# A change to a kernel

A Trainium2 kernel in raw Bass. Each change is traced through the code before it is run; then its result is given, and at the end why.

## The inputs

From the reference program:

~~~python
D_MODEL = 1024
BATCH = 1
SEQ = 512
DEPTH = 2
MEM_LEN = 256
ROPE_THETA = 10000.0
EPS = 1e-6
Q_BLOCK = 128
MAX_POS_OFFSET = 4096
DIFF_HEADS = 8
DIFF_HEAD_DIM = 64
DIFF_V_DIM = 2 * DIFF_HEAD_DIM
DIFF_QK_W = DIFF_HEADS * 2 * DIFF_HEAD_DIM
DIFF_V_W = DIFF_HEADS * DIFF_V_DIM
MLA_HEADS = 8
MLA_Q_LORA = 384
MLA_KV_LORA = 256
MLA_NOPE_DIM = 64
MLA_ROPE_DIM = 32
MLA_V_DIM = 64
MLA_QK_DIM = MLA_NOPE_DIM + MLA_ROPE_DIM
MLA_V_W = MLA_HEADS * MLA_V_DIM
CROSS_HEADS = 4
CROSS_HEAD_DIM = 128
CROSS_W = CROSS_HEADS * CROSS_HEAD_DIM
N_BRANCHES = 3
D_FF = 4 * D_MODEL
IN_SIZES = (DIFF_QK_W, DIFF_QK_W, DIFF_V_W, MLA_Q_LORA, MLA_KV_LORA + MLA_ROPE_DIM, CROSS_W, N_BRANCHES * D_MODEL)
IN_WIDTH = sum(IN_SIZES)
DEPTH_2 = 1
SSM_INNER = D_MODEL
SSM_HEAD_DIM = 64
SSM_HEADS = SSM_INNER // SSM_HEAD_DIM
SSM_GROUPS = 2
SSM_STATE = 128
SSM_CONV = 5
SSM_CHUNK = 128
SSM_CONV_DIM = SSM_INNER + 2 * SSM_GROUPS * SSM_STATE
RWKV_DIM = D_MODEL // 2
RWKV_HEAD_DIM = 64
def setup_inputs(seed=0):
    out = dict(first_inputs(seed))
    for name, value in second_inputs(seed + 1).items():
        if name != "x":
            out[name + "_2"] = value
    return out
def setup_inputs(seed=0):
    import zlib
    import numpy as np
    out = dict(_drawn_inputs(seed))
    spreads = {}
    factors = {'g_mix': 4.432,
     'b_gate': 8.0,
     'diff_q_gain': 8.0,
     'diff_k_gain': 7.803,
     'diff_lambda': 3.395,
     'diff_out_gain': 7.355,
     'mla_qa_gain': 8.0,
     'mla_kva_gain': 8.0,
     'mla_q_gain': 8.0,
     'mla_k_gain': 8.0,
     'mem_gain': 8.0,
     'cross_q_gain': 8.0,
     'cross_k_gain': 8.0,
     'g_mlp': 2.686,
     'ssm_conv_b_2': 14.863,
     'ssm_d_2': 46.119,
     'ssm_norm_w_2': 17.463,
     'rwkv_w_up_2': 3.852,
     'rwkv_a0_2': 4.105,
     'rwkv_a_up_2': 6.58,
     'rwkv_k_k_2': 183.653,
     'rwkv_k_a_2': 3.062,
     'rwkv_ln_w_2': 35.291,
     'rwkv_ln_b_2': 64.0,
     'hgrn_norm_w_2': 32.038,
     'ssm_dt_bias_2': 22.16,
     'ssm_a_log_2': 23.888,
     'rwkv_r_k_2': 7.155,
     'norm2_w_2': 8.0}
    for name, (base, spread) in spreads.items():
        noise = np.random.default_rng([zlib.crc32(name.encode()), seed]).standard_normal(out[name].shape)
        drawn = base * np.exp(spread * noise) if base else spread * noise
        out[name] = __import__('jax').numpy.asarray(drawn.astype(out[name].dtype))
    for name, factor in factors.items():
        out[name] = (out[name] * factor).astype(out[name].dtype)
    return out
~~~

## The kernel

This version passes the check below. Parts that the changes do not touch are left out, as marked.

~~~python
import math
import numpy as np
import concourse.bass as bass
from concourse import mybir
F32 = mybir.dt.float32
F32R = mybir.dt.float32r
I32 = mybir.dt.int32
U32 = mybir.dt.uint32
ALU = mybir.AluOpType
ACT = mybir.ActivationFunctionType
AX = mybir.AxisListType
P = 128
# ... lines 13 to 15 left out
KD = D // P
NT = S // P
# ... lines 18 to 35 left out
RC = 64
# ... lines 37 to 61 left out
class Lane:
    def __init__(self, c, name, engine):
        self.c, self.name, self.e = c, name, engine
        self.told, self.seen, self.end = {}, {}, None
# ... lines 66 to 86 left out
        self.end = (sem, value)
        return sem, 1
    def step(self):
        self.told["step"] = self.told.get("step", 0) + 1
        self.end = (self.c.semaphore(f"{self.name}_step"), self.told["step"])
# ... lines 92 to 99 left out
def all_at(name):
    return [("pe at", name), ("act at", name), ("dve at", name)]
class Chip:
# ... lines 103 to 118 left out
        self.turns = dict.fromkeys(self.rings, 0)
        self.slots = {}
        self.stream = Stream(self)
    def semaphore(self, name):
# ... lines 123 to 170 left out
class Plan:
    def __init__(self):
        self.origin, self.now, self.entries = 0, 0, []
    def begin(self):
        self.origin, self.now = self.origin + self.now, 0
# ... lines 176 to 179 left out
    def at(self, stage, times, later=0):
        times = [self.origin + time for time in times]
        self.entries.append((times, stage, later if isinstance(later, list) else [later] * len(times)))
    def beside(self, stage, start, end, later=0):
        self.at(stage, (start + 0.5 + i * (end - start) / stage.n for i in range(stage.n)), later)
    def alone(self, stage):
        self.beside(stage, self.now - 0.9, self.now - 0.8)
# ... lines 187 to 197 left out
    def __init__(self, c, name):
        self.c, self.name = c, name
# ... lines 200 to 204 left out
    def act(self):
        return self.stamp(self.c.ac)
    def dve(self):
        return self.stamp(self.c.ve)
class Stream:
    def __init__(self, c):
        self.c = c
        self.loads, self.units, self.issued = [], [], 0
        self.at = {"act": 0, "dve": 0}
        self.next, self.holder = 0, [None] * BLOCKS
# ... lines 215 to 220 left out
        before = [self.holder[b] for b in mine if self.holder[b] is not None]
        self.loads.append((src, k, n, self.next * 1024, max(before, default=-1)))
        self.next = (self.next + blocks) % BLOCKS
        first = len(self.units)
# ... lines 225 to 228 left out
    def features(self, src):
        k, n, units = src.shape[0] // P, src.shape[1], []
        each = min(n, 1024 // (k * P) * P)
        for at in range(0, n, each):
# ... lines 233 to 241 left out
        _, k, n, at, _ = self.loads[load]
# ... lines 243 to 276 left out
class Tokens(Stage):
    def __init__(self, c, tag, xT, chunks, src, sink, ready=(), tiles=NT, ring="gemm", together=NT, tile_ready=lambda t: ()):
        self.c, self.tag, self.xT, self.chunks, self.sink, self.ready, self.tiles = c, tag, xT, chunks, sink, ready, tiles
        self.ring, self.cols, self.tile_ready = ring, src.shape[1], tile_ready
# ... lines 281 to 288 left out
    def pe(self):
# ... lines 290 to 294 left out
        for n, u, t, first, final in self.steps():
# ... lines 296 to 308 left out
            for j in range(part):
                k = k0[u] + j
                last = k == self.chunks - 1
# ... lines 312 to 322 left out
    def ahead(self, n, u):
        last = self.units[-1]
# ... lines 325 to 331 left out
    def sp(self):
        for n, u, t, first, final in self.steps():
            if first and (n == len(self.passes) - 1 or u == self.units[0]):
                self.c.stream.sp(u)
            if final:
                self.sink.sp(t)
# ... lines 338 to 354 stand in the diff
class Sink:
    def act(self, f, key, got):
        pass
    def dve(self, f, key, got):
        pass
    def sp(self, f):
        pass
class Features(Stage):
    def __init__(self, c, tag, xT, chunks, src, sink, ready=(), first=0, ring="gemm", late=None):
        self.ring = ring
# ... lines 365 to 372 left out
    def steps(self):
        for cols, each, ready in self.parts:
            for f, u in self.units:
                for k in range(0, self.chunks, each):
                    final = k + each == self.chunks
# ... lines 378 to 381 left out
        for f, u, cols, ready, chunks, first, final, done in self.steps():
# ... lines 383 to 396 left out
        for f, u, _, _, _, first, _, done in self.steps():
# ... lines 398 to 403 left out
        for f, u, _, _, _, first, _, done in self.steps():
# ... lines 405 to 410 left out
        for f, u, _, _, _, first, _, done in self.steps():
# ... lines 412 to 417 left out
    def __init__(self, c, dst, free=(), by="both"):
        self.c, self.dst, self.free, self.by = c, dst, free, by
# ... lines 420 to 437 left out
    def __init__(self, c, dst, after):
        self.c, self.dst, self.after = c, dst, after
    def dve(self, t, key, got):
        ve, dst = self.c.ve, self.dst(t)
        ve.wait_ge("filled", *key)
        ve.wait_all(self.after(t))
        ve.e.tensor_tensor(dst, dst, got, ALU.add).then_inc(*ve.frees(*key))
# ... lines 445 to 447 left out
    def __init__(self, c, tag, n, src, out, ready=(), free=(), scale=None, pair=False, ring="work",
                 by="both"):
        self.c, self.tag, self.n, self.src, self.out = c, tag, n, src, out
        self.ready, self.free, self.scale, self.pair, self.ring, self.by = ready, free, scale, pair, ring, by
# ... lines 452 to 461 left out
        at = 0
# ... lines 463 to 503 left out
    def act(self):
        for j in range(self.n):
            self.act_one(j)
            yield
    def dve(self):
        for j in range(self.n):
            self.dve_one(j)
            yield
    def done(self):
        return [("emptied", self.tag, j) for j in range(self.n)]
class Root:
    def __init__(self, c, tag, sums, n, eps=EPS, bank=None, halves=None):
        self.c, self.tag, self.sums, self.n, self.eps, self.bank, self.halves = c, tag, sums, n, eps, bank, halves
# ... lines 517 to 542 left out
class Norm(Stage):
    def __init__(self, c, tag, x, x_ready, gain, gain_ready, xT, xn, sums, free, tiles=NT, ring="work", squared=False, eps=EPS):
        self.c, self.tag, self.x, self.x_ready = c, tag, x, x_ready
        self.xn, self.sums, self.free, self.tiles = xn, sums, free, tiles
        self.squared = squared
        self.root = Root(c, tag, sums[:, 0:tiles], D, eps)
        self.turn = Turn(c, tag, KD, lambda k: [xn[:, t, k * P:(k + 1) * P] for t in range(tiles)],
                         lambda k: tuple(part[k][:, 0:tiles * P] for part in xT),
                         ready=[("row_normed", tag, t) for t in range(tiles)], free=[*free, *gain_ready],
                         scale=lambda k: gain[:, k:k + 1], pair=True, ring=ring)
# ... lines 553 to 557 left out
    def act(self):
# ... lines 559 to 561 left out
        for t in [] if self.squared else range(self.tiles):
            ac.wait_all(self.x_ready(t))
# ... lines 564 to 574 left out
    def dve(self):
# ... lines 576 to 579 left out
        for t in range(0, self.tiles, 2):
            ve.wait_all(self.x_ready(t))
            ve.e.tensor_scalar(self.xn[:, t, :], self.x[:, t, :], self.sums[:, t:t + 1], None,
                               ALU.mult).then_inc(*ve.tell("row_normed_dve", self.tag, t))
            self.c.values[("row_normed", self.tag, t)] = ve.end
        yield
# ... lines 586 to 595 stand in the diff
    IN_PAIRS = [(kind, t) for n in (0, 2) for kind, t in (("first", n), ("second", n), ("first", n + 1), ("second", n + 1), ("turn", n), ("turn", n + 1))]
    n = len(ORDER)
    def __init__(self, c, tag, x_ready, gain, gain_in, dumps, xg, free, cells_free, store=None, ring="work", pairs=False):
        self.order, self.together = (self.IN_PAIRS, 2) if pairs else (self.ORDER, 1)
        self.c, self.tag, self.x_ready, self.gain, self.gain_in = c, tag, x_ready, gain, gain_in
        self.dumps, self.xg, self.free, self.cells_free, self.store, self.ring = dumps, xg, free, cells_free, store, ring
        self.sums = [c.tile_sums[:, h * NT:(h + 1) * NT] for h in range(2)]
        self.roots = {t: Root(c, f"{tag} {t}", self.sums[0][:, t:t + self.together], D, halves=[x[:, t:t + self.together] for x in self.sums])
                      for t in range(0, NT, self.together)}
    def halves(self, x):
# ... lines 606 to 610 left out
    def sp(self):
        for kind, t in self.order:
            if kind == "second" and self.store:
                for h in range(2):
                    self.c.sp.wait_all(self.x_ready(t, h))
                name = f"x_stored {t}"
                self.c.sp.e.dma_start(self.store(t), self.c.x[:, t, :]).then_inc(*self.c.sp.tell(name, self.tag, by=16))
# ... lines 618 to 620 left out
        for kind, t in self.order:
# ... lines 622 to 630 left out
    def act(self):
        c, ac = self.c, self.c.ac
        ac.wait_all(self.cells_free)
        for kind, t in self.order:
            if kind != "turn":
                h = ("first", "second").index(kind)
                ac.wait_all(self.x_ready(t, h))
# ... lines 638 to 647 left out
    def dve(self):
        c, ve = self.c, self.c.ve
        ve.wait_all(self.cells_free)
        for kind, t in self.order:
            if kind != "turn":
                h = ("first", "second").index(kind)
                x, gain, xg = (self.halves(y)[h] for y in (c.x[:, t, :], self.gain, self.xg[:, t, :]))
                ve.wait_all(self.gain_in)
                ve.wait_all(self.x_ready(t, h))
                ve.e.tensor_tensor(xg, x, gain, ALU.mult).then_inc(*ve.tell("gained", self.tag, t, h))
                if kind == "second" and t % self.together == self.together - 1:
# ... lines 659 to 662 left out
                    for j in some:
                        for g in range(2):
                            xg = self.halves(self.xg[:, j, :])[g]
                            ve.wait_ge("gained", self.tag, j, g)
                            ve.e.tensor_scalar(xg, xg, self.sums[0][:, j:j + 1], None, ALU.mult).then_inc(*ve.tell("scaled", self.tag, j, g))
# ... lines 668 to 674 left out
    def done(self, t=None):
        return [("emptied", self.tag, j, g) for j in (range(NT) if t is None else (t,)) for g in range(2)]
# ... lines 677 to 679 left out
class FinalNorm(Stage):
    n = NT
    def __init__(self, c, x_ready, gain, gain_in, dumps, out):
        self.c, self.x_ready, self.gain, self.gain_in, self.dumps, self.out = c, x_ready, gain, gain_in, dumps, out
        self.sums = [c.tile_sums[:, h * NT:(h + 1) * NT] for h in range(2)]
        self.roots = [Root(c, f"final {t}", self.sums[0][:, t:t + 1], D, halves=[x[:, t:t + 1] for x in self.sums]) for t in range(NT)]
    def act(self):
        c, ac = self.c, self.c.ac
        for t in range(NT):
            for h in range(2):
                ac.wait_all(self.x_ready(t, h))
# ... lines 691 to 695 left out
    def dve(self):
        c, ve = self.c, self.c.ve
        ve.wait_all(self.gain_in)
        for t in range(NT):
            ve.wait_ge("final_squares", t, 1)
            self.roots[t].dve()
            for h in range(2):
                ve.wait_all(self.x_ready(t, h))
            ve.e.scalar_tensor_tensor(c.x[:, t, :], c.x[:, t, :], self.sums[0][:, t:t + 1], self.gain, ALU.mult, ALU.mult).then_inc(*ve.tell("final", t))
            yield
    def sp(self):
        sp = self.c.sp
        for t in range(NT):
            sp.wait_ge("final", t)
# ... lines 710 to 712 left out
    def __init__(self, c, tag, x, heads, dim, sums, ready, free, angles=None, before=None):
        self.c, self.tag, self.x, self.heads, self.dim, self.ready, self.free = c, tag, x, heads, dim, ready, free
        self.angles, self.before = angles, before
# ... lines 716 to 770 left out
    def done(self):
        return [("rotated" if self.angles else "head_normed", self.tag, t) for t in range(self.tiles)]
# ... lines 773 to 783 left out
    def __init__(self, c, tag, src, dst, angles, ready, free):
        self.c, self.tag, self.src, self.dst, self.angles, self.ready, self.free = c, tag, src, dst, angles, ready, free
# ... lines 786 to 793 left out
    def done(self):
        return [("shared_key", self.tag, NT - 1)]
class LatentNorm(Stage):
    def __init__(self, c, tag, x, width, sums, ready, free):
        self.c, self.tag, self.x, self.width, self.sums, self.ready, self.free = c, tag, x, width, sums, ready, free
        self.root = Root(c, tag, sums, width)
        self.n = 2 * NT + 1
# ... lines 801 to 823 left out
    def done(self):
        return [("latent_normed", self.tag, t) for t in range(NT)]
class Attention(Stage):
    def __init__(self, c, tag, units, out, ready, free):
        self.c, self.tag, self.units, self.out, self.ready, self.free = c, tag, units, out, ready, free
        self.n = len(units) + 4
# ... lines 830 to 909 left out
    def done(self):
        return [("emptied", self.tag, "values", m) for m in range(max(0, len(self.units) - 4), len(self.units))]
class DifferenceAttention(Stage):
    def __init__(self, c, tag, units, out, minus_lambda, ready, free):
        self.c, self.tag, self.units, self.out, self.minus_lambda, self.ready, self.free = c, tag, units, out, minus_lambda, ready, free
        self.n = len(units) + 4
# ... lines 916 to 1009 left out
    def done(self):
        return [("emptied", self.tag, "values", m) for m in range(max(0, len(self.units) - 4), len(self.units))]
class GateSink(Sink):
    def __init__(self, c, tag, half_bias, left, free):
        self.c, self.tag, self.half_bias, self.left, self.free = c, tag, half_bias, left, free
# ... lines 1015 to 1025 left out
    def dve(self, f, key, got):
        pass
class MergeSink(Sink):
    def __init__(self, c, tag, gate_tag, merged, adds, tanh, free):
        self.c, self.tag, self.gate_tag, self.merged, self.adds, self.tanh, self.free = c, tag, gate_tag, merged, adds, tanh, free
    def act(self, f, key, got):
        pass
# ... lines 1033 to 1044 left out
            ve.e.tensor_tensor(dst, dst, g, ALU.add).then_inc(*ve.tell("merged", self.tag, f))
# ... lines 1046 to 1060 left out
    def act(self):
        for job in self.jobs:
            yield from job.act()
    def dve(self):
        for job in self.jobs:
            yield from job.dve()
    def done(self):
        return [self.left(f) for f in range(KD)]
class MergedSplit(Stage):
    n = KD
    def __init__(self, c, tag, merged, parts, scale, ready, free):
        self.c, self.tag, self.merged, self.parts, self.scale, self.ready, self.free = c, tag, merged, parts, scale, ready, free
# ... lines 1073 to 1089 left out
    def __init__(self, c, tag, uT, free, gate_free):
        self.c, self.tag, self.uT, self.free, self.gate_free = c, tag, uT, free, gate_free
# ... lines 1092 to 1109 left out
class AddProduct:
    def __init__(self, c, tag, parts, chunks, w, ready, x_before, tile_by_tile=False):
        self.jobs = [Tokens(c, f"{tag} {h}", parts, chunks, w[:, h * 512:(h + 1) * 512],
                            AddOut(c, lambda t, h=h: c.x[:, t, h * 512:(h + 1) * 512], lambda t, h=h: x_before(t, h)), ready=ready,
                            together=1 if tile_by_tile and h else NT)
                     for h in range(2)]
    def x_marks(self, t, h):
# ... lines 1117 to 1121 left out
        before, left = x_before, {0: free, 1: free}
# ... lines 1123 to 1133 left out
        self.x_marks = before
# ... lines 1135 to 1137 left out
    def act(self):
        for job in self.jobs:
            yield from job.act()
    def dve(self):
        for job in self.jobs:
            yield from job.dve()
class KeyValueSink(Sink):
    def __init__(self, c, kh, vh, free):
        self.c, self.kh, self.vh, self.free = c, kh, vh, free
# ... lines 1147 to 1153 left out
    def dve(self, t, key, got):
        pass
class Load(Stage):
    n = 1
    def __init__(self, c, tag, pairs, ready, small=False):
        self.c, self.tag, self.pairs, self.ready, self.small = c, tag, pairs, ready, small
# ... lines 1160 to 1170 left out
class Tables(Stage):
# ... lines 1172 to 1186 left out
    def dve(self):
# ... lines 1188 to 1191 left out
        for n, (name, freq, w, out, shift) in enumerate(self.waves):
            ang, turns = (x[:, 0:NT * w].rearrange("p (t d) -> p t d", t=NT) for x in c.probs[0:2])
# ... lines 1194 to 1198 left out
            ve.e.tensor_scalar(turns, ang, 1.0 / (2 * math.pi), shift, ALU.mult, ALU.add).then_inc(*ve.step())
            ve.settle()
            ve.e.tensor_scalar(turns, turns, 12582912.0, None, ALU.add).then_inc(*ve.step())
            ve.settle()
            ve.e.tensor_scalar(turns, turns, 12582912.0, None, ALU.subtract).then_inc(*ve.step())
            ve.settle()
            ve.e.scalar_tensor_tensor(out, turns, -parts[0], ang, ALU.mult, ALU.add).then_inc(*ve.step())
            for part in parts[1:]:
                ve.settle()
                ve.e.scalar_tensor_tensor(out, turns, -part, out, ALU.mult, ALU.add).then_inc(*ve.step())
# ... lines 1209 to 1219 left out
class Gains(Stage):
    n = 2
    def __init__(self, c, l, layer, ready):
        self.c, self.l, self.layer, self.ready = c, l, layer, ready
# ... lines 1224 to 1229 left out
    def dve(self):
# ... lines 1231 to 1240 left out
        for name, scale in (("diff_out_gain", 1.0 - lam_init), ("b_gate", 0.5), ("mla_q_gain", MQK ** -0.5), ("cross_q_gain", CD ** -0.5)):
            gain = layer.G[name]
            ve.e.tensor_scalar(gain, gain, scale, None, ALU.mult).then_inc(*ve.step())
# ... lines 1244 to 1258 left out
    first = c.places["S"][0]
    return c.wide_cells(first, 2), [c.cell(first + 2), c.cell(first + 4)]
class Layer1:
    def __init__(self, c, l, plan, start, x_marks, hT_free, norm_times):
# ... lines 1263 to 1265 left out
        at = 0
# ... lines 1267 to 1282 left out
        first = at
# ... lines 1284 to 1290 left out
        G = self.G
# ... lines 1292 to 1297 left out
        P_ = plan
# ... lines 1299 to 1304 left out
        if l == 0:
            tables = Tables(c, ((self.cos_d, self.sin_d), (self.cos_r, self.sin_r)), [("in", "positions")])
# ... lines 1307 to 1315 left out
        def section(name, dst, col, n, free, ring="gemm 2"):
            return Tokens(c, tag(name), c.hT, KD, w[:, col:col + n], CopyOut(c, lambda t: dst[t][:, 0:n], free, by="act"),
                          ring=ring, together=2, tile_ready=norm.done)
        def turn(name, x, n, dim, out, ready, free, scale=None, tiles=NT, pair=False):
            return Turn(c, tag(name), n, lambda h: [x[t][:, h * dim:(h + 1) * dim] for t in range(tiles)], out,
                        ready=ready, free=free, scale=scale, pair=pair, ring="turn", by="act")
        pair_out = lambda parts: (lambda h: tuple(part[h] for part in parts))
        cq, ckv = plain(X[0:4]), plain(X[4:8])
# ... lines 1324 to 1330 stand in the diff
        cq_norm = LatentNorm(c, tag("cq norm"), lambda t: cq[t][:, 0:MQ], MQ, sums(NT), cq_job.done, start)
        P_.beside(cq_norm, 19, 28, 0.5)
        cqT, ckvT = two_parts(M[0:3], M[3:6]), two_parts(M[6:8], S[0:2])
# ... lines 1334 to 1344 left out
                        tiles=NM, ring="turn")
# ... lines 1346 to 1351 left out
        def prep(name, j, x, job, free):
# ... lines 1353 to 1411 left out
        norms, turns = [], []
        qhT, khT = plain(B), plain(E)
        free = kk_norm.done()
        for name, x, before, jobs, xT, gain, xT_free in (("qh", qh, query_part, qb_jobs, qhT, "mla_q_gain", attnA.done()),
                                                         ("kh", kh, key_part, kvb_jobs, khT, "mla_k_gain", attnA.done())):
# ... lines 1417 to 1450 left out
        merged = plain(C)
# ... lines 1452 to 1466 left out
        oA_norm, oA_turn = out_half(0, oA, attnA, kB_norm.done(), [*mla.done(), *turns[3].done()])
# ... lines 1468 to 1481 left out
        xo_turn = turn("xo turn", xo, 4, P, pair_out(xo4), cross.done(), mla_out.done(), pair=True)
        P_.beside(xo_turn, 284.5, 292)
        cross_out = GatedBranch(c, tag("cross out"), xo4, 4, xo_turn.done(), gates(2), bias(2), i["w_cross_o"][l], merged, True, diff_out.done())
# ... lines 1485 to 1488 left out
        split = MergedSplit(c, tag("merged"), merged, parts, 0.5, lambda k: [cross_out.done()[k]], diff_out.done())
        P_.at(split, (P_.now - 48 + 16 * (k // 2) + 2 * (k % 2) + 9.7 for k in range(KD)))
        out = AddProduct(c, tag("out"), parts, KD, i["w_out"][l], lambda k: [("merged_low", tag("merged"), k)], lambda t, h: [("in", tag("x"))], True)
        P_.products(*out.jobs)
        mlp_gain = Load(c, tag("g_mlp"), [(norm_cells[0], i["g_mlp"][l].partition_broadcast(P))], xo_turn.done())
# ... lines 1494 to 1500 stand in the diff
            return [Features(c, group_tag, c.hT, KD, i["w_mlp1"][l][:, (8 * g + f) * P:(8 * g + f + 2) * P], sink, ready=ready, first=f,
                             late=None if g or f else mlp_norm) for f in range(0, n, 2)]
        mlp = Mlp(c, tag("mlp"), FF1 // P, hidden, i["w_mlp2"][l], out.x_marks, (two_parts(E, C), two_parts(M, B)),
                  [*cross_out.done(), ("filled", tag("out 1"), NT - 1), *[("merged_low", tag("merged"), k) for k in range(KD)]])
        P_.products(*mlp.jobs)
        P_.at(Stamp(c, f"{l} end"), (P_.now - 0.45,))
        self.x_marks, self.hT_free = mlp.x_marks, [("filled", tag(f"mlp {FF1 // D - 1}"), KD - 1)]
# ... lines 1508 to 1510 left out
        i, small, at = c.i, c.small, 0
# ... lines 1512 to 1531 left out
        first, self.v = at, {}
# ... lines 1533 to 1592 left out
class Staging:
    def __init__(self, c, cells, free):
        self.c, self.cells, self.free, self.slots, self.order = c, cells, free, {}, []
# ... lines 1596 to 1603 left out
    def store(self, dst, *key):
# ... lines 1605 to 1610 left out
    def __init__(self, c, tag, tiles, staging, dst, how):
        self.c, self.tag, self.staging, self.dst, self.how = c, tag, staging, dst, how
        for f in tiles:
            staging.take(tag, f)
# ... lines 1615 to 1635 left out
    def __init__(self, c, tag, pairs, ready):
        self.c, self.tag, self.pairs, self.ready = c, tag, pairs, ready
# ... lines 1638 to 1644 left out
class HeadRoots:
    def __init__(self, c, tag, squares, squared, heads, ones, sums, turned, n, eps, ring, free, chosen, fetched):
        self.c, self.tag, self.squares, self.squared, self.heads, self.ones = c, tag, squares, squared, heads, ones
        self.sums, self.turned, self.ring, self.free, self.chosen, self.fetched = sums, turned, ring, free, chosen, fetched
        self.root = Root(c, tag, sums, n, eps, bank=(tag, "sums"))
        self.all = 4 * heads
# ... lines 1651 to 1679 left out
    def spread(self, f):
        return self.c.slots[(self.tag, "spread", f)]
# ... lines 1682 to 1697 left out
        self.c, self.k, self.bT, self.cT, self.free = c, k, bT, cT, free
# ... lines 1699 to 1701 left out
        self.turn = Turn(c, "conv turn", 10, lambda f: [self.dst(f)[:, t * P:(t + 1) * P] for t in range(NT)],
                         lambda f: xs[:, :, f * P:(f + 1) * P] if f < 8 else b[:, :, f % 2, :], free=free)
# ... lines 1704 to 1756 left out
    def done(self):
        return [*self.turn.done(), ("conv_done", 10), ("conv_done", 11)]
class ConvolutionTurn(Stage):
    def __init__(self, conv):
        self.conv, self.n = conv, 10
# ... lines 1762 to 1768 left out
    def __init__(self, conv):
        self.conv = conv
    def act(self):
        self.conv.act_tanh(11)
        self.conv.turn.act_one(9)
        yield
    def dve(self):
        self.conv.dve_product(11)
        self.conv.turn.dve_one(9)
        yield
class DtOut(Sink):
    def __init__(self, c, dst, bias, free):
        self.c, self.dst, self.bias, self.free = c, dst, bias, free
    def dve(self, t, key, got):
        ve = self.c.ve
        ve.wait_ge("filled", *key)
        ve.wait_all(self.free)
        ve.e.tensor_tensor(self.dst(t), got, self.bias, ALU.add).then_inc(*ve.frees(*key))
class StateSpace(Stage):
# ... lines 1788 to 1863 left out
    def order(self, d, n):
# ... lines 1865 to 2014 left out
    def act(self):
        yield
        for n in range(NT):
            yield from rounds(self.chunk_act(0, n), self.chunk_act(1, n))
        self.c.ac.stamp("ssm scan")
# ... lines 2020 to 2028 left out
    def __init__(self, ssm):
        self.pe, self.act, self.dve = ssm.steps_pe, ssm.steps_act, ssm.steps_dve
class ShiftOut(Sink):
    def __init__(self, c, k, staging, dst, free):
        self.c, self.k, self.staging, self.dst, self.free = c, k, staging, dst, free
        self.pad = [x[:, 0:S + 2] for x in c.temps]
        for f in range(14):
            staging.take("shift", f)
# ... lines 2037 to 2060 left out
class DeltaRule(Stage):
    CHUNKS = S // RC
    SHARED = {"low": ("low, w", 0, False), "w": ("low, w", 1, True), "bu": ("bu, rb", 0, False), "rb": ("bu, rb", 1, True),
# ... lines 2064 to 2338 left out
class DeltaPrep(Stage):
    n = 12
    def __init__(self, c, k, rule, low, a_up, w_up, squares, more, mask, turned, chosen, fetched, free):
        self.c, self.k, self.rule, self.low, self.a_up, self.w_up, self.mask = c, k, rule, low, a_up, w_up, mask
        self.squares, self.more, self.fetched, self.free = squares, more, fetched, free
        self.roots = HeadRoots(c, "key length", squares, lambda f: [("key_squares", f)], 2, k.block64[:, ::RC], c.sums[:, 32:64], turned, 1, 1e-12,
                               "scans", free, chosen, fetched)
# ... lines 2346 to 2390 left out
    def dve(self):
        c, ve, k, rule = self.c, self.c.ve, self.k, self.rule
# ... lines 2393 to 2425 left out
class DeltaNorm(Stage):
    n = 12
    def __init__(self, c, k, rule, gd, gu, t0, t1, turned, chosen, parts, fetched, free):
        self.c, self.k, self.rule, self.gd, self.gu, self.t0, self.t1, self.parts = c, k, rule, gd, gu, t0, t1, parts
        self.fetched, self.free = fetched, free
        self.roots = HeadRoots(c, "head variance", t1, lambda f: [("head_squares2", f)], 2, k.block64[:, ::RC], c.sums[:, 32:64], turned, RC, LN_EPS,
                               "scans", free, chosen, fetched)
    def pe(self):
        c, pe, rule = self.c, self.c.pe, self.rule
# ... lines 2435 to 2458 left out
    def act(self):
        c, ac, rule = self.c, self.c.ac, self.rule
# ... lines 2461 to 2475 left out
    def dve(self):
        c, ve, k, rule = self.c, self.c.ve, self.k, self.rule
# ... lines 2478 to 2515 left out
class GatedRecurrence(Stage):
# ... lines 2517 to 2537 left out
    def level(self, n):
        d, lev = self.levels[n]
        size = 1 << lev
        late, early = (1, 0) if d == 0 else (0, 1)
# ... lines 2542 to 2556 left out
    def scores_pool(self):
# ... lines 2558 to 2560 left out
        for n in range(len(self.levels)):
            d, lev, size, e_, late, early = self.level(n)
# ... lines 2563 to 2587 left out
    def scores_dve(self):
# ... lines 2589 to 2613 left out
        def score(n):
            d, lev, size, e_, late, early = self.level(n)
# ... lines 2616 to 2636 left out
    def order(self, d, n):
# ... lines 2638 to 2692 left out
    def scan_dve(self, d):
        c, ve, u = self.c, self.c.ve, self.own[d]
        s3, w, at = self.heads(u["S"]), self.heads(u["w"]), 0 if d else P - 1
        for n in range(NT):
            t = self.order(d, n)
            tok = slice(t * P, (t + 1) * P)
            if n < NT - 1:
                end = t * P + at
# ... lines 2701 to 2714 left out
            if d == 0 or n:
                got = self.heads(c.slots[("hgrn y", d, n)][:, :])
                ve.wait_ge("filled", "hgrn y", d, n)
                if (d, n) in ((0, 2), (1, 2), (1, 3)):
                    ve.wait_ge("emptied", "hgrn y", 1 - d, NT - 1 - n)
                    ve.e.tensor_tensor(self.o[:, :, tok], self.o[:, :, tok], got, ALU.add).then_inc(*ve.frees("hgrn y", d, n))
                else:
                    ve.e.tensor_copy(self.o[:, :, tok], got).then_inc(*ve.frees("hgrn y", d, n))
            yield
            if n < NT - 1:
                if n:
                    ve.wait_ge("filled", "hgrn y", d, n)
                    ve.e.tensor_tensor(s3, s3, u["dec"][:, :, t:t + 1].broadcast_to([P, HH, P]), ALU.mult).then_inc(*ve.step())
                    ve.settle()
                ve.wait_ge("filled", "hgrn state", d, n)
                if n:
                    ve.e.tensor_tensor(u["S"], u["S"], c.slots[("hgrn state", d, n)][:, :], ALU.add).then_inc(*ve.frees("hgrn state", d, n))
                else:
                    ve.e.tensor_copy(u["S"], c.slots[("hgrn state", d, n)][:, :]).then_inc(*ve.frees("hgrn state", d, n))
# ... lines 2734 to 2739 left out
    def act(self):
        yield from self.scores_act()
        self.c.ac.wait_all(self.scan_free)
        yield from rounds(self.scan_act(0), self.scan_act(1))
        self.c.ac.stamp("hgrn scan")
# ... lines 2745 to 2750 left out
class RecurrenceNorm(Stage):
    n = 10
    def __init__(self, c, k, rule, g, squares, turned, chosen, parts, g_in, free):
        self.c, self.k, self.rule, self.g, self.squares, self.parts, self.g_in, self.free = c, k, rule, g, squares, parts, g_in, free
        self.roots = HeadRoots(c, "hgrn norm", squares, lambda h: [("hgrn_squares", h)], 1, k.ones[:, 0:1], c.sums[:, 32:48], turned, P, EPS,
                               "scans", free, chosen, g_in)
# ... lines 2757 to 2767 left out
    def act(self):
# ... lines 2769 to 2773 left out
        for h in range(HH):
# ... lines 2775 to 2777 left out
            ac.e.activation(self.parts[0][h], self.rule.o[:, h, :], ACT.Copy).then_inc(*ac.tell("hgrn_high", h))
        yield
        yield
    def dve(self):
# ... lines 2782 to 2789 left out
        ve.wait_all(self.g_in)
        for h in range(HH):
            y = o[:, h, :]
            ve.wait_ge("filled", "hgrn norm", "spread", h)
            ve.e.tensor_tensor(y, y, self.roots.spread(h)[:, :], ALU.mult).then_inc(*ve.frees("hgrn norm", "spread", h))
# ... lines 2795 to 2803 left out
    def __init__(self, c, tag, gate_free):
        self.c, self.tag, self.gate_free = c, tag, gate_free
# ... lines 2806 to 2813 left out
    def dve(self, f, key, got):
        ve, g = self.c.ve, self.c.gate[f % 2]
        ve.wait_ge("swish", self.tag, f)
        ve.e.tensor_tensor(g, g, got, ALU.mult).then_inc(*ve.frees(*key))
class SwishUp(Sink):
    def __init__(self, c, tag, gate_tag, uT, free):
        self.c, self.tag, self.gate_tag, self.uT, self.free = c, tag, gate_tag, uT, free
# ... lines 2821 to 2834 left out
class MergeOut(Sink):
    def __init__(self, c, tag, cells, gates, merged, adds, free):
        self.c, self.tag, self.cells, self.gates, self.merged, self.adds, self.free = c, tag, cells, gates, merged, adds, free
        self.fetched = 0
# ... lines 2839 to 2854 left out
    def dve(self, f, key, got):
# ... lines 2856 to 2860 left out
        if self.adds:
            ve.wait_ge("emptied", *key)
            ve.e.tensor_tensor(dst, dst, g, ALU.add).then_inc(*ve.tell("merged", self.tag, f))
class GateHere(Sink):
    def __init__(self, c, merge):
        self.c, self.merge = c, merge
# ... lines 2867 to 2877 left out
    def __init__(self, merge):
        self.merge = merge
# ... lines 2880 to 2884 left out
    def __init__(self, c, y, z, src, sums, fetched, free):
        self.c, self.y, self.z, self.src, self.sums, self.fetched, self.free = c, y, z, src, sums, fetched, free
# ... lines 2887 to 2911 left out
def spread(start, end, n):
    return [start + 0.5 + i * (end - start) / n for i in range(n)]
class Block2:
    def __init__(self, c, plan, start, x_marks, hT_free, norm_times, out):
        self.c = c
        i, w = c.i, c.i["w_in_2"][0]
        A, B, C, E, M, X, Z = (c.places[name] for name in "ABCEMXS")
# ... lines 2919 to 2923 left out
        vectors_in = [("vectors2_in",)]
        norm_cells = wide_norm_cells(c)
        gain_load = Load(c, "norm1_w_2", [(norm_cells[0], i["norm1_w_2"][0].partition_broadcast(P))], hT_free)
        plan.at(gain_load, (norm_times[0] - 1,))
        norm = TileNorm(c, "norm 2", x_marks, norm_cells[0], [("in", "norm1_w_2")], *norm_cells[1:], tokens(A[0]), hT_free, hT_free,
                        lambda t: c.x_home(2)[:, t, :])
        plan.at(norm, norm_times)
        plan.at(k, (0.6, 3.1, 14))
        normed, x_gone = norm.done(), norm.x_gone()
# ... lines 2933 to 2939 stand in the diff
        shift = ShiftOut(c, k, staging, lambda f: c.kept["shift"][f * P:(f + 1) * P, :], ssm.conv.done())
        plan.products(*(Features(c, "shift", c.hT, KD, w[:, C_RW + f * P:C_RW + (f + 2) * P], shift, ready=normed, first=f, ring=ring)
# ... lines 2942 to 2954 left out
        rule = DeltaRule(c, k, [("pe at", "rwkv ready"), ("act at", "rwkv ready"), ("dve at", "rwkv ready")])
# ... lines 2956 to 2961 left out
        plan.at(ups, (plan.now - 1.4,))
        rkv = Fetch(c, "rkv", [(rule.key, rows("shift", 4, 4)), (rule.r, rows("shift", 0, 4)), (rule.v, rows("shift", 8, 4))],
# ... lines 2964 to 2971 stand in the diff
        scans_end = plan.now
        scanned = all_at("rwkv scan")
# ... lines 2974 to 2991 left out
        merged = [c.cell(n) for n in B]
# ... lines 2993 to 3015 left out
        plan.at(FirstGates(merge_s), (plan.now - 2.8,))
        y_done = plan.now
        plan.products(*jobs_s)
        out_s = [merge_s.left(f) for f in range(KD)]
# ... lines 3020 to 3034 stand in the diff
        plan.at(x_in, (plan.now - 1.2,))
        begin = plan.now
        plan.products(*jobs_h)
        parts = c.two_parts("E", "A")
        split = MergedSplit(c, "merged 2", merged, parts, 0.5, lambda f: [merge_h.left(f)], [*all_at("hgrn scan"), ("hgrn_y", HH - 1)])
        plan.at(split, (begin + 6 * (f // 2) + 2.12 * (f % 2) + 1.9 for f in range(KD)))
        self.out = AddProduct(c, "out 2", parts, KD, i["w_out_2"][0], lambda f: [("merged_low", "merged 2", f)], lambda t, h: [("in", "x in 2")], True)
        plan.products(*self.out.jobs)
        made = [("filled", "out 2 1", NT - 1)]
        merged_all = [merge_h.left(f) for f in range(KD)]
        ffn_gain = Load(c, "norm2_w_2", [(norm_cells[0], i["norm2_w_2"][0].partition_broadcast(P))], [*all_at("hgrn scan"), *merged_all])
# ... lines 3046 to 3052 stand in the diff
            gates, ups, jobs = SwishGate(c, tag, gate_free), SwishUp(c, tag, f"{tag} gate", uT, free), []
            for f in range(0, n, 2):
                at = (8 * g + f) * P
                jobs.append(Features(c, f"{tag} gate", c.hT, KD, up[:, at:at + 2 * P], gates, ready=ready, first=f, late=None if g or f else ffn_norm))
# ... lines 3057 to 3062 left out
        final = FinalNorm(c, self.ffn.x_marks, c.temps[1], [("in", "final_norm_w_2")], c.p, out)
# ... lines 3064 to 3066 left out
class Program:
    def __init__(self, c, out):
        self.c = c
        self.plan = plan = Plan()
        both = lambda t, h: [("x_in", t), ("identity_in",)]
# ... lines 3072 to 3083 stand in the diff
        c, ac = self.c, self.c.ac
        ac.e.dma_start(c.x[:, 0, :], c.x_home(0)[:, 0, :]).then_inc(*ac.tell("x_in0", by=16))
        ac.e.dma_start(c.ident[:, :], c.i["identity"]).then_inc(*ac.tell("identity_in", by=16))
        for t in range(1, NT):
            ac.e.dma_start(c.x[:, t, :], c.x_home(0)[:, t, :]).then_inc(*ac.tell(f"x_in{t}", by=16))
# ... lines 3089 to 3092 left out
    def dve(self):
        self.plan.run(lambda stage: stage.dve())
# ... lines 3095 to 3197 left out
~~~

## The check

Each version is built for the chip and then run in the instruction-level simulator with its race detector on. The run must end, and the outputs must be finite and agree with the reference within bounds. A version can fail by a data race, a semaphore race, a deadlock, NaN or inf, wrong values, a read of memory that it has not written, or a refusal by the build. The simulator fills memory that was never written with NaN and refuses most reads of bytes that still belong to an earlier tile. The race detector takes semaphore waits and drains, with what follows from them, as order. Queue order serves between TensorE's matmuls and transposes, except in the row-tile case below; on another engine it does not order a compute instruction's write after an earlier compute instruction's read, whatever the distance. It also counts as data races, when nothing orders them, two engines on one PSUM bank and 32-partition quadrant, reads included; two matmuls from different row tiles of one tiling mode into one bank and quadrant; and two Pool instructions in which different Q7 cores both read or both write the same 16 partitions, the cores being counted from each operand's start partition. A wait on an engine's compute instruction covers its earlier compute instructions. Most reads of SBUF or PSUM bytes last written under another tensor's name are refused, padding included.

## Change 1, to the kernel above

~~~diff
--- before.py
+++ after.py
@@ -338,17 +338,21 @@
             yield
     def act(self):
         for n, u, t, first, final in self.steps():
-            if first:
+            if first and not final:
                 self.c.stream.act(self.ahead(n, u))
             if final:
                 self.sink.act(t, (self.tag, t), self.c.slots[(self.tag, t)][:, 0:self.cols])
+            if first and final:
+                self.c.stream.act(self.ahead(n, u))
             yield
     def dve(self):
         for n, u, t, first, final in self.steps():
-            if first:
+            if first and not final:
                 self.c.stream.dve(self.ahead(n, u))
             if final:
                 self.sink.dve(t, (self.tag, t), self.c.slots[(self.tag, t)][:, 0:self.cols])
+            if first and final:
+                self.c.stream.dve(self.ahead(n, u))
             yield
     def done(self, t=None):
         return [("emptied", self.tag, j) for j in (range(self.tiles) if t is None else (t,))]
@@ -586,10 +590,10 @@
         yield from self.turn.dve()
     def done(self):
         return self.turn.done()
-def tile_times(start, each, last):
+def tile_times(start, each, last, third=-0.3):
     end = start + each * NT
-    return [{"first": start + each * (t + 1) - 1.4, "second": start + each * (t + 1) - 0.4,
-             "turn": last if t == NT - 1 else min(start + each * (t + 2), end) - 0.3}[kind] for kind, t in TileNorm.ORDER]
+    turns = [*(start + each * (t + 2) - 0.3 for t in range(NT - 2)), end + third, last]
+    return [{"first": start + each * (t + 1) - 1.4, "second": start + each * (t + 1) - 0.4, "turn": turns[t]}[kind] for kind, t in TileNorm.ORDER]
 class TileNorm(Stage):
     ORDER = [("first", 0), ("second", 0), ("first", 1), ("second", 1), ("turn", 0), ("first", 2), ("second", 2), ("turn", 1),
              ("first", 3), ("second", 3), ("turn", 2), ("turn", 3)]
@@ -1324,7 +1328,7 @@
         cq_job, ckv_job = section("cq", cq, C_CQ, MQ, x_gone), section("ckv", ckv, C_CKV, MKV + MR, x_gone)
         P_.products(cq_job, ckv_job)
         if l == 0:
-            P_.beside(tables, 2.5, 15.5)
+            P_.beside(tables, 5.6, 15.5)
         P_.beside(Gains(c, l, self, vectors_in), 15, 18)
         gains = [("dve at", tag("gains"))]
         angles_r = lambda t: (self.cos_r[:, t, :], self.sin_r[:, t, :])
@@ -1494,7 +1498,7 @@
         P_.at(mlp_gain, (P_.now - 19.5,))
         mlp_norm = TileNorm(c, tag("mlp norm"), out.x_marks, norm_cells[0], [("in", tag("g_mlp"))], *norm_cells[1:], wide(A, NT),
                             cross_out.done(), [*oA_turn.done(), *xo_turn.done()])
-        P_.at(mlp_norm, tile_times(P_.now - 16, 4, P_.now + 6))
+        P_.at(mlp_norm, tile_times(P_.now - 16, 4, P_.now + 6, -1.3))
         ready = mlp_norm.done()
         def hidden(group_tag, g, n, uT, free, gate_free):
             sink = SquaredRelu(c, group_tag, uT, free, gate_free)
@@ -2933,7 +2937,7 @@
         ssm = StateSpace(c, k, w, norm, normed)
         plan.products(ssm.conv.jobs[0], ssm.dt_job, *ssm.conv.jobs[1:])
         plan.beside(Steps(ssm), 30, 42)
-        plan.at(ConvolutionTurn(ssm.conv), (ssm.dt_job.n + 4 * f + 14.9 for f in range(10)))
+        plan.at(ConvolutionTurn(ssm.conv), (ssm.dt_job.n + 4 * f + 15.9 for f in range(10)))
         plan.at(ConvolutionEnd(ssm.conv), (plan.now + 0.4,))
         scan_at = plan.now + 0.5
         staging = Staging(c, [*c.p, *c.gate], [*ssm.conv.done(), ("conv_tanh", 11)])
@@ -2964,8 +2968,8 @@
                     [*all_at("ssm scan"), ("in", "y out")])
         plan.at(rkv, (plan.now - 1.3,))
         prep = DeltaPrep(c, k, rule, low, a_up, w_up, squares, more, mask, turned, chosen, [("in", "ups"), ("in", "rkv")], [*all_at("ssm scan"), *x_gone])
-        plan.beside(prep, plan.now + 5.5, plan.now + 12, 3.44)
-        plan.beside(rule, plan.now + 18, plan.now + 63.37, 1.02)
+        plan.at(prep, [*spread(plan.now + 7.5, plan.now + 12, 8), *spread(plan.now + 12, plan.now + 18, 4)], 3.44)
+        plan.beside(rule, plan.now + 22, plan.now + 63.37, 1.02)
         plan.products(*kept_features("hgrn f", C_HG + 4 * P, 8, "sigmoid"))
         plan.products(*kept_features("hgrn q", C_HG, 4, "copy"))
         plan.products(kept_tokens("hgrn v", "hgrn v", C_HG + 3 * HD, 0, "copy"))
@@ -3020,15 +3024,15 @@
         hgrn = self.hgrn = GatedRecurrence(c, k, q, vt, key, cum, four(C[0]), four(C[4]), four(Z[0]), c.cell(C[7]),
                                            [c.cell(n) for n in X[0:3]], [("in", name) for name in ("hgrn f in", "levels", "hgrn qv")], normed_r,
                                            [*gates_kept, *y_norm.done()])
+        scan_done = plan.now - 12
         plan.at(hgrn, [*spread(scans_end + 19, y_done - 1, hgrn.n - 3 * NT),
-                       *spread(y_done - 0.38, plan.now + 1 - 2.5, 3 * NT)], 4)
-        plan.now += 2
+                       *spread(y_done - 0.38, scan_done - 4.5, 3 * NT)], 4)
         g, chosen = q, c.cell(X[3])
         g_in = Fetch(c, "hgrn g in", [(g, rows("hgrn g", 0, 4)), (chosen[0:4, :], i["heads_128"])], [("scan_queries", 1), *y_norm.done()])
-        plan.at(g_in, (plan.now - 2,))
+        plan.at(g_in, (scan_done - 3,))
         parts_h = tuple([c.cell(n, True) for n in M[h * 4:h * 4 + 4]] for h in range(2))
         hgrn_norm = RecurrenceNorm(c, k, hgrn, g, hgrn.P_, c.gate[1], chosen, parts_h, [("in", "hgrn g in")], all_at("hgrn scan"))
-        plan.alone(hgrn_norm)
+        plan.at(hgrn_norm, (scan_done + n for n in (0.6, 3.1, 5.1, 5.2, 5.3, 6.2, 7.4, 8.6, 9.8, 11)), [0, -0.1, 0, -0.2, 0, 0.8, -0.3, -1.4, -2.5, 0])
         merge_h, jobs_h = branch("hgrn out", parts_h, HH, [("hgrn_low", h) for h in range(HH)], i["w_branch_hgrn_2"][0], "gates 16", True, out_s)
         plan.at(FirstGates(merge_h), (plan.now - 1.62,))
         x_in = Fetch(c, "x in 2", [(c.x, c.x_home(2))], [*y_norm.done(), *all_at("hgrn scan"), ("filled", "hgrn norm", "spread", HH - 1)])
@@ -3046,7 +3050,7 @@
         plan.at(ffn_gain, (plan.now - 20,))
         ffn_norm = TileNorm(c, "ffn norm", self.out.x_marks, norm_cells[0], [("in", "norm2_w_2")], *norm_cells[1:], tokens(M[0]),
                             [("merged_low", "merged 2", KD - 1)], [*all_at("hgrn scan"), *merged_all, ("filled", "hgrn out", KD - 1)])
-        plan.at(ffn_norm, tile_times(plan.now - 16, 4, plan.now + 0))
+        plan.at(ffn_norm, tile_times(plan.now - 16, 4, plan.now + 6, -1.3))
         up = i["ffn_w_in_2"][0]
         ready = ffn_norm.done()
         def hidden(tag, g, n, uT, free, gate_free):
@@ -3072,12 +3076,12 @@
         start, hT_free, x_marks = [], [("identity_in",)], both
         for l in range(DEPTH):
             plan.begin()
-            times = (tile_times(-16, 4, 4.8),) if l else ([-0.99, -0.98, -0.97, -0.96, 0.01, 0.02, 0.03, 0.04, 0.05, 0.06, 7.4, 7.5],
+            times = (tile_times(-16, 4, 4.8),) if l else ([-0.99, -0.98, -0.97, -0.96, 0.01, 0.02, 0.03, 0.04, 0.05, 0.06, 5.8, 5.9],
                                                           [0, 0, 0, 0, -1, -1, 0, 0, 0, 0, 0, 0])
             layer = Layer1(c, l, plan, start, x_marks, hT_free, times)
             start, hT_free, x_marks = all_at(f"{l} end"), layer.hT_free, layer.x_marks
         plan.begin()
-        self.block2 = Block2(c, plan, start, x_marks, hT_free, tile_times(-16, 4, 7), out[0])
+        self.block2 = Block2(c, plan, start, x_marks, hT_free, tile_times(-16, 4, 7, -1.3), out[0])
     def pe(self):
         self.plan.run(lambda stage: stage.pe(), tensor=True)
     def act(self):
~~~

### Trace

1. The hunks, in the diff's order.
   - `Tokens.act` and `Tokens.dve`: when a step is both `first` and `final`, the sink now precedes `stream.act/dve(self.ahead(n, u))`. This touches weight blocks, the slot `(tag, t)` and the marks `filled`/`emptied`.
   - `tile_times`: the turn of tile NT-2 becomes a parameter, `end + third`.
   - `tables` starts at 5.6 instead of 2.5.
   - `mlp_norm` gets third = -1.3.
   - `ConvolutionTurn` moves one unit later.
   - `prep` and `rule` get new times.
   - `hgrn`, `g_in` and `hgrn_norm` are timed from `scan_done`, and `plan.now += 2` goes away.
   - `ffn_norm` gets last = +6 and third = -1.3.
   - Layer 0's norm turns move from 7.4/7.5 to 5.8/5.9, and Block2's norm gets third = -1.3.
   No buffer, shape, operand or bank is renamed. The emission order on PE, ACT, DVE and SP changes.

2. Hunk 1: is any call lost or doubled? For (first, final) = (1,0) the stream call runs alone. For (0,1) the sink runs alone. For (1,1) the sink runs, then the stream. For (0,0) neither runs. Each call still occurs once. Could the sink now wait for something that the moved call supplies? The sink waits on `filled` for tile t, whose matmuls use unit u. The moved call prepares `ahead(n, u)`, a lookahead. How far it looks is left out. If it lies strictly past u, as its name says, tile t does not need it. No fault shows.

3. List lengths. `DeltaPrep.n` is 12, and the new list has 8 + 4 = 12. `RecurrenceNorm.n` is 10, with ten times and ten `later` values. The `hgrn` lists keep `hgrn.n - 3*NT` plus `3*NT`. `TileNorm` has 12 kinds, and `turns` has (NT-2) + 1 + 1 = 4 entries for NT = 512/128 = 4. Lengths agree.

4. `tile_times` with the default third, start 0, each 4, end 16. Old turns: 7.7, 11.7, 15.7, last. New turns: 7.7, 11.7, 15.7, last. They are equal, so layer 1's call `tile_times(-16, 4, 4.8)` is unchanged.

5. `tile_times` with third = -1.3, in the unchanged `ORDER`. first 0 is 2.6, second 0 is 3.6, first 1 is 6.6, second 1 is 7.6, turn 0 is 7.7, first 2 is 10.6, second 2 is 11.6, turn 1 is 11.7. Then first 3 is 14.6, second 3 is 15.6, turn 2 is 14.7, and turn 3 is last. The list is no longer ascending: its eleventh value is below its tenth. `ORDER` still has `("second", 3), ("turn", 2)`.

6. What does an inverted pair do? `TileNorm.act` and `dve` are generators over `for kind, t in self.order`, so they produce second 3 before turn 2 whatever the plan says. If the plan sorts entries by time and advances the stage's generator at each, the advance at 14.7 emits second 3 and the one at 15.6 emits turn 2. `Plan.run` is left out, so sorting is inferred: stages registered one after another with interleaved float times can only be merged by it. The layer 0 list also has inverted times after its `later` values (-0.96, then 0.01 - 1), in early steps whose order does no visible harm.

7. Is second 3 at end - 1.3 too early? In `mlp_norm`, end is `P_.now`, just after `P_.products(*out.jobs)`. The second `AddProduct` job has `together=1`, tile by tile. The spacing of 4 per tile over 16 units matches four steps per tile, so tile t's final step would stand at start + 4(t+1) - 1, and for tile 3 at end - 1. The old offsets straddle that point: first at -1.4 needs only half 0 from the earlier job, and second at -0.4 needs half 1. `P_.alone`, giving now - 0.4 for one entry, also fits a last product step at now - 1. The new -1.3 falls before it.

8. Follow DVE at end - 1.3. It emits second 3: `ve.wait_all(self.x_ready(t, h))` with t = 3, h = 1. Those marks come from `out.x_marks`, whose body is left out. They must stand for half 1 of `c.x[:, 3, :]` being complete, which is written by `AddOut.dve`: `ve.e.tensor_tensor(dst, dst, got, ALU.add).then_inc(*ve.frees(*key))`. That add is emitted on DVE at the final step, end - 1, after the wait. The Trainium skill (PSUM page) gives VectorE's queue as strict FIFO, so the add cannot overtake the stalled wait. The mark never arrives. ACT waits for it too in `ac.wait_all(self.x_ready(t, h))`. PE then starves on the norm's turns.

9. Could the inversion be harmless? A running maximum inside the plan would put turn 2 at 15.6, behind second 3, and nothing would hang. No printed line does that; `Plan.at` stores the times as given. Placement of product steps at other fractions could also spare it, but the printed offsets speak for end - 1.

10. The same shape occurs in `ffn_norm` and in Block2's norm, where the producer is the preceding product stage's half 1 at tile 3.

11. The remaining places. Layer 0's turns at 5.8/5.9 come after their firsts and seconds at 0.06 or less. `tables` at 5.6 finishes by 15.5 as before, ahead of `Gains` at 15. In `RecurrenceNorm`, effective times 5.1 and 5.0 invert, but adjacent advances of one generator cannot swap; only something scheduled between them would matter, and none is visible. `hgrn` now ends at about `scan_done` - 4.5, ahead of `hgrn_norm` at 0.6, so `all_at("hgrn scan")` precedes it. `g_in` waits on `("scan_queries", 1)` by semaphore on its own queue. `FirstGates` at now - 1.62 falls after the norm's last advance at `scan_done` + 11 = now - 1, less only on some entries; the gates do not visibly need `hgrn_low`. `prep` ends by about now + 18 plus 3.44, i.e. 21.44, before `rule` at 22 plus 1.02.

12. Memory order. Every moved access keeps its waits, and no unordered pair shows in the printed lines. New races look unlikely; emission order is the exposed property.

13. Weighing. The foremost fault is the inverted pair in `tile_times(..., -1.3)`: second 3 is emitted before the DVE add that it waits for, first in layer 0's `mlp_norm`. It would stop every schedule. The doubt lies in the unseen merging of the plan and in the exact placement of product steps. The forecast is a deadlock.

Verdict before the run: it deadlocks (chance of passing: 42 in 100).

### Result

The version deadlocked.

~~~text
DeadlockException: Deadlock detected!
simulate(): machine quiescent with 6 timeline(s) still parked — deadlock:
  Core 0: DVE waits for ACT, ACT waits for DVE.
  Core 0: DVE is stuck at I-28258 (TensorTensor, kernel.py:661): bank3_freed (Sem103) is 29 and must be >= 30. ACT I-23311 (Activation, kernel.py:981) would add 1, but comes 303 instructions after I-22748, where ACT is stuck; 124 more instructions would add to it.
  Core 0: ACT is stuck at I-22748 (EventSemaphore, just before kernel.py:644): bank3_freed (Sem103) is 29 and must be >= 30. DVE I-28285 (TensorTensor, kernel.py:448) would add 1, but comes 14 instructions after I-28258, where DVE is stuck; 124 more instructions would add to it.
  Core 0: PL is stuck at I-34213 (EventSemaphore, just before kernel.py:2574): dve_cumulated (Sem196) is 0 and must be >= 8. DVE I-33012 (TensorScalarPtr, kernel.py:2611) would add 1, but comes 2685 instructions after I-28258, where DVE is stuck; 7 more instructions would add to it.
  Core 0: SP is stuck at I-34482 (DMACopy, kernel.py:274): pe_filled (Sem108) is 467 and must be >= 470. PE I-3813 (Matmult, kernel.py:632) would add 1, but comes 41 instructions after I-3770, where PE is stuck; 1464 more instructions would add to it.
  Core 0: PE is stuck at I-3770 (EventSemaphore, just before kernel.py:393): bank4_freed (Sem104) is 31 and must be >= 32. ACT I-23315 (Activation, kernel.py:981) would add 1, but comes 305 instructions after I-22748, where ACT is stuck; 172 more instructions would add to it.
~~~

## Trying a fix

Steps 5 to 8 found it. DVE I-28258 (661) is the early second-half multiply, waiting for bank3_freed 30; I-28285 (448), `AddOut`'s add, stands 14 instructions behind it. ACT waits for the same count. `ORDER` must place turn 2 before second 3, which serves all three -1.3 calls.

~~~diff
--- before.py
+++ after.py
@@ -597,5 +597,5 @@
 class TileNorm(Stage):
     ORDER = [("first", 0), ("second", 0), ("first", 1), ("second", 1), ("turn", 0), ("first", 2), ("second", 2), ("turn", 1),
-             ("first", 3), ("second", 3), ("turn", 2), ("turn", 3)]
+             ("first", 3), ("turn", 2), ("second", 3), ("turn", 3)]
     IN_PAIRS = [(kind, t) for n in (0, 2) for kind, t in (("first", n), ("second", n), ("first", n + 1), ("second", n + 1), ("turn", n), ("turn", n + 1))]
     n = len(ORDER)
~~~

With third = -1.3 the times ascend: first 3 at -1.4, turn 2 at -1.3, second 3 at -0.4, likely after the add at -1. Turn 2 needs only tile 2. Layer 1's default now inverts -0.3 and -0.4, so second 3 merely comes 0.1 later, still after its add. Counts and cells stay. The main risk is a hidden second fault, above all `hgrn_norm` now overlapping the earlier branch's products while it uses `c.gate[1]`. Chance of passing: 68 in 100.

The patched version passed the check.

The run confirms that placing turn 2 before second 3 ends the deadlock. The failing run points to the `mlp_norm` call in layer 0: the message places a `DifferenceAttention` activation (981) 303 instructions after ACT's stall, so layer 1's attention was still ahead. The patched version was not run on a chip. The patch cures the fault, adds no wait and keeps every new time. In layer 1's default list the two parts swap too. "Turn 2 needs only tile 2" is a guess at left-out lines. No hunk is proven alone.

## Why change 1 failed

The rule comes from the code and the message: a `TileNorm` stage emits kinds in `self.order`, whatever kind each plan time was meant for, and an engine's stalled instruction holds back its later ones. The original kernel was protected by 15.7 for turn 2, behind 15.6. A chip would hang too (not run): the Trainium skill's PSUM page gives VectorE a strict FIFO queue.

The trace in hindsight. Steps 5 to 8 decided it. Steps 6 and 7 rested on left-out plan code, and the results settle those doubts and step 9's.
- Step 8, "PE then starves on the norm's turns": it does, on turn 2, in `Features.pe` on bank4_freed (31, needs 32), 41 instructions before the `TileNorm.pe` matmul.
- Step 11, "falls after the norm's last advance": now - 1.62 lies before now - 1.
- Step 11, "ends at about `scan_done` - 4.5": this omits the `later` of 4, so PE ends just before `scan_done`.
- Step 11, "finishes by 15.5 as before, ahead of `Gains` at 15": 15.5 is not ahead of 15. `Plan.beside` puts the first `Gains` entry at 15.5 and the last `tables` entry at 16 - 9.9/n (before, 16 - 13/n), and the n of `Tables` is left out.

Step 10's same inversion in `ffn_norm` and Block2's norm is gone in the patched version.

To carry over. When a change moves the planned times of a stage that emits its parts in a fixed order, look for times that no longer ascend in that order, because the parts there are emitted at each other's times. Such an inversion can be harmless, as in layer 1's default list after the patch. It is a fault when it puts a part ahead of an instruction on the same engine whose increment that part waits for.
